# A change to a kernel

A Trainium2 kernel in raw Bass. Each change is traced through the code before it is run; then its result is given, and at the end why.

## The inputs

From the reference program:

~~~python
D_MODEL = 1024
BATCH = 1
SEQ = 1024
DEPTH = 1
HEAD_DIM = 64
N_HEADS = 4
BRANCH_W = N_HEADS * HEAD_DIM
N_BRANCH = 4
Q_BLOCK = 128
CMP_BLOCK = 32
SEL_BLOCK = 64
SEL_TOPK = 16
NSA_WINDOW = 512
SWA_WINDOW = 128
SWA_KV_HEADS = 2
RET_CHUNK = 128
RMS_EPS = 1e-6
LN_EPS = 1e-5
NEG_INF = -1e30
TINY = 1e-30
FORCED_SCORE = 1e4
IN_WIDTHS = (
    BRANCH_W, 6 * HEAD_DIM, 3 * N_HEADS, BRANCH_W,
    BRANCH_W, SWA_KV_HEADS * HEAD_DIM, SWA_KV_HEADS * HEAD_DIM, BRANCH_W,
    BRANCH_W, BRANCH_W, BRANCH_W, BRANCH_W,
    BRANCH_W, BRANCH_W, BRANCH_W, BRANCH_W,
)
IN_W = sum(IN_WIDTHS)
IN_OFFSETS = tuple(int(v) for v in np.cumsum(IN_WIDTHS)[:-1])
DEPTH_2 = 2
N_EVEN = (DEPTH_2 + 1) // 2
N_ODD = DEPTH_2 // 2
W_A = D_MODEL
CONV_K = 31
A_GROUPS = 8
H_B = 4
DQK_B = D_MODEL // (2 * H_B)
DV_B = D_MODEL // H_B
W_B = H_B * DV_B
CHUNK = 64
H_C = 8
QK_NOPE = 128
QK_ROPE = 64
V_HEAD = 128
Q_LORA = 3 * D_MODEL // 8
KV_LORA = D_MODEL // 4
W_C = H_C * V_HEAD
def setup_inputs(seed=0):
    out = dict(first_inputs(seed))
    for name, value in second_inputs(seed + 1).items():
        if name != "x":
            out[name + "_2"] = value
    return out
def setup_inputs(seed=0):
    import zlib
    import numpy as np
    out = dict(_drawn_inputs(seed))
    spreads = {}
    factors = {'cmp_pos': 6.573, 'sink': 8.0, 'even_gn_b_2': 4.138, 'odd_g_q_2': 8.0, 'odd_g_kv_2': 6.972}
    for name, (base, spread) in spreads.items():
        noise = np.random.default_rng([zlib.crc32(name.encode()), seed]).standard_normal(out[name].shape)
        drawn = base * np.exp(spread * noise) if base else spread * noise
        out[name] = jnp.asarray(drawn.astype(out[name].dtype))
    for name, factor in factors.items():
        out[name] = (out[name] * factor).astype(out[name].dtype)
    return out
~~~

## The kernel

This version passes the check below. Parts that the changes do not touch are left out, as marked.

~~~python
from contextlib import ExitStack
import numpy as np
import concourse.bass as bass
from concourse import mybir
P = 128
D = 1024
S = 1024
NT = S // P
HALF = 512
BLK = 8
HD = 64
NEG = -1e30
TINY = 1e-30
RMS_EPS = 1e-6
LN_EPS = 1e-5
SLOPES = [2.0 ** (-8.0 * (h + 1) / 4) for h in range(4)]
CONV_K = 31
H_B = 4
# ... lines 19 to 31 left out
STREAM += [(f"lstm{h}", 8) for h in range(H_B)]
STREAM += [("out_b", 8), ("conv", 24), ("out_a", 8)]
STREAM += [("zc", 8), ("lat", 6), ("fin", 8), ("mla", 16), ("out_c", 8), ("dft", 16), ("fd", 2), ("out_d", 4)]
# ... lines 35 to 38 left out
N_CHUNKS = _n
N_CHUNKS_PADDED = N_CHUNKS + N_CHUNKS % 2
# ... lines 41 to 51 stand in the diff
            return ctx.enter_context(nc.semaphore(name))
        H_hi = sb("H_hi", 0, [P, NT, S], F32R)
        H_lo = sb("H_lo", 32, [P, NT, S], F32R)
        w_raw = [sb(f"w_raw{s}", 64 + 4 * s, [P, BLK * P]) for s in range(2)]
        w_hi = [sb(f"w_hi{s}", 72 + 4 * s, [P, BLK * P], F32R) for s in range(2)]
        w_lo = [sb(f"w_lo{s}", 80 + 4 * s, [P, BLK * P], F32R) for s in range(2)]
# ... lines 58 to 62 left out
        cols2 = sb("cols2", 121.5, [P, 96])
        V = 122
# ... lines 65 to 74 left out
        ps = [nc.alloc_psum_tensor(f"ps{i}", [P, 2 * HALF], F32) for i in range(4)]
        w_loaded = [sem(f"w_loaded{s}") for s in range(2)]
        w_copied = sem("w_copied")
        w_split = sem("w_split")
        slot_free = sem("slot_free")
        out_ready = sem("out_ready")
        evac_act = sem("evac_act")
        evac_dve = sem("evac_dve")
# ... lines 83 to 86 left out
        dve_own = sem("dve_own")
        block = ctx.enter_context(nc.Block())
        @block.sync
        def _(sp):
# ... lines 91 to 97 left out
        def _(pool):
# ... lines 99 to 109 left out
        class Count:
# ... lines 111 to 122 left out
            def leave(self, times):
                assert self.n - self.base == self.step, (self.n - self.base, self.step)
                self.n = self.base + self.step * times
                self.var = None
        own = {}
        def link(eng, which, ins):
            c = own[which]
            eng.wait_ge(c.s, c.inc(ins))
# ... lines 131 to 148 left out
        def mm3(pe, out, wh, wl, ah, al, first, last, opens=False):
            mm = pe.matmul(out, wh, ah, start=first, stop=False)
            if opens:
                mm.then_inc(slot_free, 1)
            pe.matmul(out, wh, al, start=False, stop=False)
            return pe.matmul(out, wl, ah, start=False, stop=last)
        def pe_gemm(pe, name, n, kt, hi, lo, k0=0):
            n0, g0, per = CHUNK0[name] if isinstance(name, str) else name, tiles["pe"], BLK // kt
# ... lines 157 to 173 left out
        def each_tile(eng, which, n, body):
            g0 = tiles[which]
            def one(j, par):
                eng.wait_ge(out_ready, g0 + 1 + j)
# ... lines 178 to 180 left out
        def copy_half(eng, which, n, dst):
            def one(j, t):
                if which == "act":
                    eng.activation(dst[:, j, 0:HALF], t[:, 0:HALF], ACT.Copy).then_inc(evac_act, 1)
                else:
                    eng.tensor_copy(dst[:, j, HALF:S], t[:, HALF:S]).then_inc(evac_dve, 1)
            each_tile(eng, which, n, one)
        shared_sems, counts = {}, {}
        def shared(name):
            if name not in shared_sems:
                shared_sems[name] = sem(name)
            return shared_sems[name]
        def since(kind, **adds):
            before = {x: counts.get((kind, x), 0) for x in adds}
            for x, n in adds.items():
                counts[kind, x] = before[x] + n
            return before
# ... lines 198 to 204 stand in the diff
                self.at = since("norm", squared=n, summed=n, rooted=1, scaled=n, hi_done=split, lo_done=split)
            def pe(self, pe):
                for k in range(self.n):
                    pe.wait_ge(self.squared, self.at['squared'] + k + 1)
                    for h in range(2):
                        mm = pe.matmul(ps[0][:, h * HALF:(h + 1) * HALF], self.ones[:],
                                       self.sq[:, k % 2, h * HALF:(h + 1) * HALF], start=k == 0, stop=k == self.n - 1)
                    mm.then_inc(self.summed, 1)
            def act(self, act):
                for k in range(self.n):
                    if k >= 2:
                        act.wait_ge(self.summed, self.at['summed'] + k - 1)
                    act.activation(self.sq[:, k % 2], self.src[:, k], ACT.Square).then_inc(self.squared, 1)
                act.wait_ge(self.summed, self.at['summed'] + self.n)
                act.activation(self.rt[:], ps[0][:], ACT.Sqrt, bias=eps_col(self.eps)).then_inc(self.rooted, 1)
                if self.hi is None:
                    return
                for k in range(self.n):
                    act.wait_ge(self.scaled, self.at['scaled'] + k + 1)
# ... lines 224 to 226 left out
                    act.activation(self.hi[:, k], t, ACT.Copy).then_inc(self.hi_done, 1)
            def dve(self, v):
                v.wait_ge(self.rooted, self.at['rooted'] + 1)
# ... lines 230 to 257 left out
        def eps_col(e):
            return cols[:, eps_cols[e]:eps_cols[e] + 1]
# ... lines 260 to 285 left out
        def dve_mod(v):
# ... lines 287 to 292 left out
            for r in range(2):
                ins = v.tensor_tensor(c_lo[:, :, r], c_sil[:], c_hi[:, :, r].bitcast(F32), ALU.subtract)
# ... lines 295 to 310 left out
        class Soft:
            def __init__(self, name, units, T, PT, st, finish=None, groups=0):
                self.units, self.T, self.PT, self.st, self.finish = units, T, PT, st, finish
                self.s_ready, self.max_done, self.exp_done, self.p_done, self.t_ready, self.pt_done, self.o_ready, \
                    self.o_out = (sem(f"{name}_{x}") for x in ("scores", "max", "exp", "p", "turned", "pt", "o", "oout"))
                self.groups = sum(u["last"] for u in units)
            def pe(self, pe, b=0, gb=0):
                U = self.units
                def scores(j):
                    u = U[j]
                    if j >= 2:
                        pe.wait_ge(self.exp_done if u["rel"] is None else self.max_done, b + j - 1)
                    t = ps[j % 2]
                    for h0 in range(0, u["L"], HALF):
                        h1 = min(u["L"], h0 + HALF)
                        n = len(u["qk"])
                        for x, (q, k) in enumerate(u["qk"]):
                            mm = pe.matmul(t[:, h0:h1], q, k[:, h0:h1], start=x == 0, stop=x == n - 1)
                    mm.then_inc(self.s_ready, 1)
# ... lines 330 to 356 stand in the diff
                    u = U[j]
                    act.wait_ge(self.max_done, b + j + 1)
                    src = ps[j % 2] if u["rel"] is None else self.T[:, j % 3]
                    st = self.st[:, j % 3]
                    if u.get("sink") is not None:
                        act.activation(st[:, 3:4], u["sink"], ACT.Exp, bias=st[:, 0:1])
                    act.activation(self.T[:, j % 3, 0:u["L"]], src[:, 0:u["L"]], ACT.Exp, bias=st[:, 0:1],
                                   scale=u["scale"], accum_out=st[:, 1:2]).then_inc(self.exp_done, 1)
# ... lines 365 to 367 left out
                for j, u in enumerate(U):
                    act.wait_ge(self.t_ready, b + j + 1)
                    w = len(u["v"]) * P
                    act.activation(self.PT[:, j % 2, 0:w], ps[2][:, 0:w], ACT.Copy).then_inc(self.pt_done, 1)
                    if j + 2 < len(U):
                        exp(j + 2)
            def dve(self, v, b=0, gb=0):
                U = self.units
                def top(j):
# ... lines 377 to 379 left out
                    src = ps[j % 2]
                    if u["rel"] is not None:
# ... lines 382 to 384 left out
                        src = T
# ... lines 386 to 389 left out
                    elif u.get("clamp"):
                        v.tensor_scalar(st[:, 0:1], st[:, 2:3], -1e20, -u["scale"], ALU.max, ALU.mult).then_inc(
                            self.max_done, 1)
                    else:
                        v.tensor_scalar(st[:, 0:1], st[:, 2:3], -u["scale"], None, ALU.mult).then_inc(self.max_done, 1)
                def fin(g, u):
                    v.wait_ge(self.o_ready, gb + g + 1)
                    self.finish(v, g, u).then_inc(self.o_out, 1)
# ... lines 398 to 404 stand in the diff
                    if u.get("sink") is not None:
                        link(v, "dve", v.tensor_tensor(st[:, 1:2], st[:, 1:2], st[:, 3:4], ALU.add))
                    if u.get("clamp"):
                        link(v, "dve", v.tensor_scalar(st[:, 1:2], st[:, 1:2], TINY, None, ALU.max))
                    link(v, "dve", v.reciprocal(st[:, 4:5], st[:, 1:2]))
                    if u.get("gate") is not None:
                        v.tensor_scalar(T[:, 0:u["L"]], T[:, 0:u["L"]], st[:, 4:5], u["gate"], ALU.mult,
                                        ALU.mult).then_inc(self.p_done, 1)
                    else:
                        v.tensor_scalar(T[:, 0:u["L"]], T[:, 0:u["L"]], st[:, 4:5], None, ALU.mult).then_inc(
# ... lines 415 to 428 stand in the diff
        rel_sel = sb("rel_sel", X + 20.125, [P, S])
# ... lines 430 to 441 left out
        prepA = sem("prepA")
        gT = proj[:, 7]
        def act_prepA(act):
# ... lines 445 to 451 left out
            act.activation(gT, gT, ACT.Sigmoid).then_inc(prepA, 1)
# ... lines 453 to 497 left out
        def unitsA():
            U = []
            for p in range(2):
                for it in range(NT):
                    for hh in range(2):
# ... lines 503 to 505 left out
                        for br in ("win", "sel", "cmp"):
                            u = dict(scale=HD ** -0.5, slope=SLOPES[h], first=hh == 0 and br == "win",
                                     last=hh == 1 and br == "cmp", start=br == "win", stop=br == "cmp",
# ... lines 509 to 597 left out
        def pe_stick(pe):
# ... lines 599 to 634 left out
            for j in range(N):
                if j + 1 < N:
                    z(j + 1)
                sums(j)
                if j >= 1:
# ... lines 640 to 645 stand in the diff
                link(act, "act", act.activation(E2[:, 0:w], E2[:, 0:w], ACT.Exp))
                act.activation(E2[:, 0:w], E2[:, 0:w], ACT.Ln, bias=1.0).then_inc(stk_e, 1)
# ... lines 648 to 657 left out
        def dve_stick(v):
# ... lines 659 to 664 left out
            def plus(j):
# ... lines 666 to 668 left out
                L, R = Lb[:, j % 2], Ls
# ... lines 670 to 672 left out
                ins = v.tensor_tensor(L[:, 0:P], L[:, 0:P], mask_lt[:], ALU.mult)
                for d in range(1, it + 1):
                    link(v, "dve", ins)
                    if d == 1:
                        ins = v.tensor_copy(R[:, P:2 * P], L[:, 0:P])
                    else:
                        ins = v.tensor_tensor(R[:, d * P:(d + 1) * P], R[:, (d - 1) * P:d * P], L[:, (d - 1) * P:d * P],
                                              ALU.add)
                ins.then_inc(stk_s, 1)
            def fin(g):
                p, it, _ = units4[2 * g]
                v.wait_ge(stk_o, g + 1)
                z = proj[:, 6 + p, it * P:(it + 1) * P]
                v.tensor_tensor(z, ps[3][:, g % 2 * HALF:g % 2 * HALF + P], z, ALU.mult).then_inc(stk_out, 1)
# ... lines 687 to 776 left out
        R = proj
# ... lines 778 to 832 left out
        G_EPOST, G_OPRE, G_OPOST, G_GNG, G_GNB, G_CB, G_HN, G_Q, G_KV, G_BG, G_INV = (
# ... lines 834 to 945 left out
        class Lstm:
# ... lines 947 to 1010 left out
            def dve(self, v):
# ... lines 1012 to 1026 left out
                def outs(it):
                    v.wait_ge(self.o, self.at['o'] + it + 1)
                    c = it % 2 * HALF
                    for d in range(2):
                        ins = v.tensor_scalar(den[:, d:d + 1], ps[2 + d][:, c + 256:c + 257], -1.0,
                                              emm[:, d, it, h:h + 1], ALU.mult, ALU.max)
                    link(v, "dve", ins)
                    for d in range(2):
                        ins = v.tensor_tensor(den[:, 2 + d:3 + d], den[:, d:d + 1], ps[2 + d][:, c + 256:c + 257],
# ... lines 1036 to 1049 left out
            def act(self, act):
# ... lines 1051 to 1053 left out
                act.activation(ss8, ss8, ACT.Sqrt, bias=eps_col(RMS_EPS), scale=1.0 / 256).then_inc(self.t, 1)
# ... lines 1055 to 1059 left out
            def act_f(self, act):
                for x in (0, 2, 1, 3):
                    act.activation(ozs[:, x], OZ[:, x], ACT.Sigmoid).then_inc(self.g, 1)
            def dve_f(self, v):
                h = self.h
                for x in range(2):
                    y = ACC[:, 2 * h + x]
                    v.wait_ge(self.g, self.at['g'] + 2 * x + 2)
                    v.wait_ge(self.f, self.at['f'] + x + 1)
                    link(v, "dve", v.scalar_tensor_tensor(out=y, in0=ps[x][:], scalar=cols2[:, G_HN + 2 * h + x:G_HN + 2 * h + x + 1],
# ... lines 1070 to 1073 left out
        lstm = [Lstm(h) for h in range(H_B)]
        split_b = Split("split_b", ACC, NT, Y_hi, Y_lo)
        Z_hi = sb("Z_hi", 0, [P, NT, S], F32R)
        Z_lo = sb("Z_lo", 32, [P, NT, S], F32R)
# ... lines 1078 to 1087 stand in the diff
        c_s = sb("c_s", W + 32.25, [P, S])
        c_rs = sb("c_rs", W + 36.25, [P, S])
        conv_w = sb("conv_w", W + 40.25, [P, NT, CONV_K + 1])
        ones_c = sb("ones_c", W + 41.5, [P, P])
# ... lines 1092 to 1177 stand in the diff
            def one(j, t):
                v.tensor_tensor(ACC[:, j], ACC[:, j], t[:], ALU.add).then_inc(evac_dve, 1)
            each_tile(v, "dve", n, one)
        xk = sb("xk", V + 24, [P, NT, S])
        norm_ep = Norm("norm_ep", ACC, NT, ones_d, cols2[:, G_EPOST:G_EPOST + 8], into=ACC)
        norm_o = Norm("norm_o", ACC, NT, ones_d, cols2[:, G_OPRE:G_OPRE + 8], hi=H_hi, lo=H_lo)
        back = sem("back")
        back_n = {"act": 0, "dve": 0}
        def act_back(act, src):
# ... lines 1187 to 1195 left out
        class Silu:
            def __init__(self, name, x, n, t):
                self.x, self.n, self.t = x, n, t
                self.sig, self.used = sem(f"{name}_sig"), sem(f"{name}_used")
# ... lines 1200 to 1240 left out
        norm_kv = Norm("norm_kv", L6[:, 3:5], 2, ones_kv, cols2[:, G_KV:G_KV + 2], hi=CK_hi, lo=CK_lo, sq=o_sq, t=o_t,
                       rs=o_rs, rt=o_rt)
# ... lines 1243 to 1296 left out
        def pe_mla(pe):
            n0, g0 = CHUNK0["mla"], tiles["pe"]
            with pe.Fori(0, H_C) as i:
                for o, (ch, b0, kt, hi, lo) in enumerate(((0, 0, 3, CQ_hi, CQ_lo), (0, 3, 3, CQ_hi, CQ_lo),
# ... lines 1301 to 1306 left out
                    for k in range(kt):
                        b = (b0 + k) * P
                        for h in range(2):
                            mm = mm3(pe, ps[(g0 + o) % 2][:, h * HALF:(h + 1) * HALF], w_hi[s][:, b:b + P],
                                     w_lo[s][:, b:b + P], hi[:, k, h * HALF:(h + 1) * HALF],
                                     lo[:, k, h * HALF:(h + 1) * HALF], k == 0, k == kt - 1,
                                     opens=b0 == 0 and k == 0 and h == 0)
# ... lines 1314 to 1335 left out
        def act_mla(act):
            g0 = tiles["act"]
# ... lines 1338 to 1343 left out
        def dve_mla(v):
            g0 = tiles["dve"]
            c = own["dve"]
            r = slice(0, ROPE)
            with v.Fori(0, H_C) as i:
# ... lines 1349 to 1354 left out
                link(v, "dve", v.tensor_tensor(QR[r], rt1[r], rt2[r], ALU.add))
                v.sem_inc(m_qr, 1)
                softM.dve(v, 8 * i, 8 * i)
            c.leave(H_C)
            tiles["dve"] += 4 * H_C
        split_c = Split("split_c", ACC, NT, Z_hi, Z_lo)
# ... lines 1361 to 1367 stand in the diff
        YD_hi = sb("YD_hi", 0, [P, 4, S], F32R)
        YD_lo = sb("YD_lo", 16, [P, 4, S], F32R)
        fu, fu_hi, fu_lo, ft, ft_hi, ft_lo = (sem(x) for x in ("fu", "fu_hi", "fu_lo", "ft", "ft_hi", "ft_lo"))
        def pe_fft1(pe):
            for t in range(NT):
                if t >= 2:
                    pe.wait_ge(fu_lo, t - 1)
                for g in range(4):
                    mm = pe.matmul(ps[t % 2][:, g * 256:(g + 1) * 256], FZ[:, g, t * P:(t + 1) * P], dft_c[:],
# ... lines 1377 to 1385 left out
        def dve_fft1(v):
            for t in range(NT):
                v.wait_ge(fu_hi, t + 1)
                src = ps[t % 2][:].rearrange("p (g x c) -> p x g c", g=4, x=2)
                v.tensor_tensor(uv(UV_lo, t), src, uv(UV_hi, t).bitcast(F32), ALU.subtract).then_inc(fu_lo, 1)
        def pe_dft(pe):
            n0, g0 = CHUNK0["dft"], tiles["pe"]
            with pe.Fori(0, NT // 2) as i:
                for par in range(2):
# ... lines 1395 to 1404 left out
                    mm.then_inc(out_ready, 1)
            tiles["pe"] += NT
        def dve_dft(v):
            def one(j, t):
                v.tensor_copy(FRN[:, j], t[:, 0:HALF]).then_inc(evac_dve, 1)
# ... lines 1410 to 1421 left out
        def dve_ft(v):
            for g in range(4):
                v.wait_ge(ft_hi, g + 1)
                v.tensor_tensor(FT_lo[:, g], ps[g % 2][:], FT_hi[:, g].bitcast(F32), ALU.subtract).then_inc(ft_lo, 1)
        def dve_fd(v):
            def one(j, t):
                v.tensor_tensor(FZ[:, 4 + j], FZ[:, 4 + j], t[:], ALU.mult).then_inc(evac_dve, 1)
# ... lines 1429 to 1443 stand in the diff
            pe_mod(pe)
# ... lines 1445 to 1447 left out
            for b in "ABCD":
                pe_gemm(pe, "proj" + b, PROJ[b], 8, H_hi, H_lo)
# ... lines 1450 to 1468 left out
                pe_gemm(pe, "br" + b, 2, 2, Ya_hi, Ya_lo)
# ... lines 1470 to 1477 stand in the diff
            norm_f.pe(pe)
# ... lines 1479 to 1486 stand in the diff
            end_phase(pe, "pe")
            for l in lstm:
                pe_gemm(pe, CHUNK0[f"lstm{l.h}"], 4, 8, H_hi, H_lo)
# ... lines 1490 to 1494 left out
                pe_gemm(pe, CHUNK0[f"lstm{l.h}"] + 4, 4, 8, H_hi, H_lo)
                end_phase(pe, "pe")
# ... lines 1497 to 1504 stand in the diff
            end_phase(pe, "pe")
# ... lines 1506 to 1509 left out
            end_phase(pe, "pe")
# ... lines 1511 to 1518 stand in the diff
            end_phase(pe, "pe")
            pe_gemm(pe, "fin", 8, 8, H_hi, H_lo)
# ... lines 1521 to 1547 left out
        def _(act):
# ... lines 1549 to 1553 left out
            for b in "ABCD":
# ... lines 1555 to 1575 left out
                copy_half(act, "act", 8, R)
# ... lines 1577 to 1585 stand in the diff
            end_phase(act, "act")
            norm_f.act(act)
# ... lines 1588 to 1596 stand in the diff
            end_phase(act, "act")
            for l in lstm:
# ... lines 1599 to 1606 left out
                l.act_f(act)
# ... lines 1608 to 1616 stand in the diff
            act.wait_ge(aux, aux_n[0])
# ... lines 1618 to 1627 left out
            end_phase(act, "act")
# ... lines 1629 to 1637 stand in the diff
            copy_half(act, "act", 6, L6)
            end_phase(act, "act")
            copy_half(act, "act", 8, FZ)
            load(act, ones_q[:], io["consts"][CI["ones_q"]])
            load(act, ones_kv[:], io["consts"][CI["ones_kv"]])
# ... lines 1643 to 1679 left out
        def _(v):
# ... lines 1681 to 1685 left out
            for b in "ABCD":
# ... lines 1687 to 1711 left out
                end_phase(v, "dve")
                copy_half(v, "dve", 8, R)
# ... lines 1714 to 1721 stand in the diff
            end_phase(v, "dve")
            norm_f.dve(v)
# ... lines 1724 to 1731 stand in the diff
            end_phase(v, "dve")
            for l in lstm:
# ... lines 1734 to 1740 left out
                end_phase(v, "dve")
                l.dve_f(v)
# ... lines 1743 to 1750 stand in the diff
            end_phase(v, "dve")
# ... lines 1752 to 1757 left out
            dve_back(v)
# ... lines 1759 to 1766 stand in the diff
            copy_half(v, "dve", 6, L6)
# ... lines 1768 to 1808 left out
def _dft():
# ... lines 1810 to 1813 left out
    scale = 1.0 / np.sqrt(float(S * P))
# ... lines 1815 to 1931 left out
    io = {n[3:]: nc.dram_tensor(n, a.shape, mybir.dt.from_np(a.dtype), kind="ExternalInput").ap()
          for n, a in arrays.items()}
# ... lines 1934 to 1937 left out
~~~

## The check

Each version is built for the chip and then run in the instruction-level simulator with its race detector on. The run must end, and the outputs must be finite and agree with the reference within bounds. A version can fail by a data race, a semaphore race, a deadlock, NaN or inf, wrong values, a read of memory that it has not written, or a refusal by the build. The simulator fills memory that was never written with NaN and refuses most reads of bytes that still belong to an earlier tile.

## Change 1, to the kernel above

~~~diff
--- before.py
+++ after.py
@@ -41,11 +41,11 @@
 CONST = ["ident", "ones_d", "ones_c", "ones_h", "ones", "sum_neg", "neg", "mask_lt", "neg_ge",
          "cum_f", "cum_b", "neg_f", "neg_b", "rot", "ones_q", "ones_kv"]
 CI = {n: i for i, n in enumerate(CONST)}
-def build(nc, io, out, debug=None):
+def build(nc, io, out):
     ctx = ExitStack()
     with ctx:
         base = (nc.sbuf_base + 63) // 64 * 64
-        n_pairs = (debug or {}).get("chunks", N_CHUNKS_PADDED) // 2
+        n_pairs = N_CHUNKS_PADDED // 2
         def sb(name, kb, shape, dt=F32):
             return nc.alloc_sbuf_tensor_at(name, shape, dt, offset=base + int(kb * 1024))
         def sem(name):
@@ -198,7 +198,9 @@
         class Norm:
             def __init__(self, name, src, n, ones, gcol, eps=RMS_EPS, shift=None, hi=None, lo=None, into=None,
                          sq=n_sq, t=n_t, rt=n_rt, rs=n_rs):
-                self.__dict__.update(locals())
+                self.name, self.src, self.n, self.ones, self.gcol, self.eps, self.shift = (
+                    name, src, n, ones, gcol, eps, shift)
+                self.hi, self.lo, self.into, self.sq, self.t, self.rt, self.rs = hi, lo, into, sq, t, rt, rs
                 self.squared, self.summed, self.rooted, self.scaled, self.hi_done, self.lo_done = (
                     shared(f"norm_{x}") for x in ("squared", "summed", "rooted", "scaled", "hi", "lo"))
                 split = n if hi is not None else 0
@@ -330,27 +332,32 @@
                 scores(0)
                 if len(U) > 1:
                     scores(1)
-                g = 0
+                g = [0]
+                def values(j):
+                    u = U[j]
+                    pe.wait_ge(self.pt_done, b + j + 1)
+                    if u["first"] and g[0] >= 2:
+                        pe.wait_ge(self.o_out, gb + g[0] - 1)
+                    nb = len(u["v"])
+                    for x, vv in enumerate(u["v"]):
+                        kk = vv.shape[0]
+                        mm = pe.matmul(u["o"](g[0]), vv, self.PT[0:kk, j % 2, x * P:(x + 1) * P],
+                                       start=u["start"] and x == 0, stop=u["stop"] and x == nb - 1)
+                    if u["last"]:
+                        mm.then_inc(self.o_ready, 1)
+                        g[0] += 1
                 for j, u in enumerate(U):
+                    if j + 2 < len(U):
+                        scores(j + 2)
                     pe.wait_ge(self.p_done, b + j + 1)
                     if j >= 1:
                         pe.wait_ge(self.pt_done, b + j)
-                    nb = len(u["v"])
-                    for x in range(nb):
+                    for x in range(len(u["v"])):
                         mm = pe.transpose(ps[2][:, x * P:(x + 1) * P], self.T[:, j % 3, x * P:(x + 1) * P], ident[:])
                     mm.then_inc(self.t_ready, 1)
-                    if j + 2 < len(U):
-                        scores(j + 2)
-                    pe.wait_ge(self.pt_done, b + j + 1)
-                    if u["first"] and g >= 2:
-                        pe.wait_ge(self.o_out, gb + g - 1)
-                    for x, vv in enumerate(u["v"]):
-                        kk = vv.shape[0]
-                        mm = pe.matmul(u["o"](g), vv, self.PT[0:kk, j % 2, x * P:(x + 1) * P],
-                                       start=u["start"] and x == 0, stop=u["stop"] and x == nb - 1)
-                    if u["last"]:
-                        mm.then_inc(self.o_ready, 1)
-                        g += 1
+                    if j >= 1:
+                        values(j - 1)
+                values(len(U) - 1)
             def act(self, act, b=0):
                 U = self.units
                 def exp(j):
@@ -398,7 +405,7 @@
                 top(0)
                 if len(U) > 1:
                     top(1)
-                g, late = 0, None
+                g, late = 0, []
                 for j, u in enumerate(U):
                     st, T = self.st[:, j % 3], self.T[:, j % 3]
                     v.wait_ge(self.exp_done, b + j + 1)
@@ -415,14 +422,13 @@
                             self.p_done, 1)
                     if j + 2 < len(U):
                         top(j + 2)
-                    if late is not None:
-                        fin(*late)
-                        late = None
+                    if late and late[0][0] <= j - 2:
+                        fin(*late.pop(0)[1:])
                     if u["last"]:
-                        late = (g, u)
+                        late.append((j, g, u))
                         g += 1
-                if late is not None:
-                    fin(*late)
+                for _, x, u in late:
+                    fin(x, u)
         T3 = sb("T3", X, [P, 3, S])
         PT2 = sb("PT2", X + 12, [P, 2, S])
         st3 = sb("st3", X + 20, [P, 3, 8])
@@ -640,6 +646,7 @@
                     pv(j - 1)
             pv(N - 1)
         def act_stick(act):
+            act.preload_act_table_set("natural_log_exp_and_others")
             def soft(j):
                 w = (units4[j][1] + 1) * P
                 act.wait_ge(stk_c, j + 1)
@@ -1078,10 +1085,10 @@
         ya = sb("ya", V, [P, NT, S])
         W = V + 32
         Uc = sb("Uc", W, [P, S + 32])
-        cacc = sb("cacc", W + 4.25, [P, S])
+        cacc = [sb("cacc0", W + 4.25, [P, S]), sb("cacc1", W + 42, [P, S])]
         c_sg = sb("c_sg", W + 8.25, [P, S])
         c_sz = sb("c_sz", W + 12.25, [P, S])
-        c_zs = sb("c_zs", W + 16.25, [P, S])
+        c_zs = [sb("c_zs0", W + 16.25, [P, S]), sb("c_zs1", W + 46, [P, S])]
         c_sq = sb("c_sq", W + 20.25, [P, S])
         c_rt = sb("c_rt", W + 24.25, [P, S])
         c_v = sb("c_v", W + 28.25, [P, S])
@@ -1092,86 +1099,113 @@
         conv_in, gn_s = sem("conv_in"), sem("gn_s")
         def act_conv(act):
             g0 = tiles["act"]
-            def sig(c):
+            def gate(c):
                 g = g0 + 3 * c
                 act.wait_ge(out_ready, g + 1)
                 if c:
                     act.wait_ge(conv_in, c)
                 act.activation(c_sg[:], ps[g % 2][:], ACT.Sigmoid).then_inc(evac_act, 1)
                 act.drain().then_inc(evac_act, 1)
+            def zgate(c):
+                g = g0 + 3 * c
                 act.wait_ge(out_ready, g + 3)
                 act.activation(c_sz[:], ps[(g + 2) % 2][:], ACT.Sigmoid).then_inc(evac_act, 1)
-            sig(0)
-            for c in range(NT):
+            gate(0)
+            zgate(0)
+            for c in range(NT + 1):
+                b = 7 * (c - 1)
+                if c:
+                    act.wait_ge(gn_s, b + 3)
+                    act.activation(c_sq[:], cacc[(c - 1) % 2][:], ACT.Square).then_inc(gn_s, 1)
                 if c + 1 < NT:
-                    sig(c + 1)
-                b = 7 * c
-                act.wait_ge(gn_s, b + 3)
-                act.activation(c_sq[:], cacc[:], ACT.Square).then_inc(gn_s, 1)
-                act.wait_ge(gn_s, b + 5)
-                act.activation(c_rt[:], ps[3][:], ACT.Sqrt, bias=eps_col(LN_EPS)).then_inc(gn_s, 1)
-                act.wait_ge(gn_s, b + 7)
-                link(act, "act", act.activation(c_v[:], cacc[:], ACT.Identity, scale=cols2[:, G_GNG + c:G_GNG + c + 1],
-                                                bias=cols2[:, G_GNB + c:G_GNB + c + 1]))
-                act.activation(c_s[:], c_v[:], ACT.Sigmoid).then_inc(gn_v, 1)
+                    gate(c + 1)
+                if c:
+                    act.wait_ge(gn_s, b + 5)
+                    act.activation(c_rt[:], ps[3][:], ACT.Sqrt, bias=eps_col(LN_EPS)).then_inc(gn_s, 1)
+                    act.wait_ge(gn_s, b + 7)
+                    x = c - 1
+                    link(act, "act", act.activation(c_v[:], cacc[x % 2][:], ACT.Identity,
+                                                    scale=cols2[:, G_GNG + x:G_GNG + x + 1],
+                                                    bias=cols2[:, G_GNB + x:G_GNB + x + 1]))
+                    act.activation(c_s[:], c_v[:], ACT.Sigmoid).then_inc(gn_v, 1)
+                if c + 1 < NT:
+                    zgate(c + 1)
             tiles["act"] += 24
         gn_v = sem("gn_v")
         def pe_conv(pe):
             n0, g0 = CHUNK0["conv"], tiles["pe"]
-            def products(c):
-                for o in range(3):
-                    n, g = n0 + 3 * c + o, g0 + 3 * c + o
-                    s, t = n % 2, ps[g % 2]
-                    pe.wait_ge(w_split, n + 1)
-                    pe.wait_ge(evac_act, g + 1)
-                    pe.wait_ge(evac_dve, g + 1)
-                    for k in range(NT):
-                        for h in range(2):
-                            mm = mm3(pe, t[:, h * HALF:(h + 1) * HALF], w_hi[s][:, k * P:(k + 1) * P],
-                                     w_lo[s][:, k * P:(k + 1) * P], H_hi[:, k, h * HALF:(h + 1) * HALF],
-                                     H_lo[:, k, h * HALF:(h + 1) * HALF], k == 0, k == NT - 1, opens=k == 0 and h == 0)
-                    mm.then_inc(out_ready, 1)
-            products(0)
-            for c in range(NT):
+            def product(c, o):
+                n, g = n0 + 3 * c + o, g0 + 3 * c + o
+                s, t = n % 2, ps[g % 2]
+                pe.wait_ge(w_split, n + 1)
+                pe.wait_ge(evac_act, g + 1)
+                pe.wait_ge(evac_dve, g + 1)
+                for k in range(NT):
+                    for h in range(2):
+                        mm = mm3(pe, t[:, h * HALF:(h + 1) * HALF], w_hi[s][:, k * P:(k + 1) * P],
+                                 w_lo[s][:, k * P:(k + 1) * P], H_hi[:, k, h * HALF:(h + 1) * HALF],
+                                 H_lo[:, k, h * HALF:(h + 1) * HALF], k == 0, k == NT - 1, opens=k == 0 and h == 0)
+                mm.then_inc(out_ready, 1)
+            def mean(c, src, x, at):
+                pe.wait_ge(gn_s, 7 * c + at)
+                for h in range(2):
+                    mm = pe.matmul(ps[2 + x][:, h * HALF:(h + 1) * HALF], ones_c[:], src[:, h * HALF:(h + 1) * HALF],
+                                   start=True, stop=True)
+                mm.then_inc(gn_s, 1)
+            for o in range(3):
+                product(0, o)
+            for c in range(NT + 1):
+                if c:
+                    mean(c - 1, cacc[(c - 1) % 2], 0, 1)
                 if c + 1 < NT:
-                    products(c + 1)
-                for x, (src, at) in enumerate(((cacc, 1), (c_sq, 4))):
-                    pe.wait_ge(gn_s, 7 * c + at)
-                    for h in range(2):
-                        mm = pe.matmul(ps[2 + x][:, h * HALF:(h + 1) * HALF], ones_c[:], src[:, h * HALF:(h + 1) * HALF],
-                                       start=True, stop=True)
-                    mm.then_inc(gn_s, 1)
+                    product(c + 1, 0)
+                if c:
+                    mean(c - 1, c_sq, 1, 4)
+                if c + 1 < NT:
+                    product(c + 1, 1)
+                    product(c + 1, 2)
             tiles["pe"] += 24
         def dve_conv(v):
             g0 = tiles["dve"]
             link(v, "dve", v.memset(Uc[:], 0.0))
             v.sem_inc(evac_dve, 1)
+            def centre(c):
+                v.wait_ge(gn_s, 7 * c + 2)
+                v.tensor_tensor(cacc[c % 2][:], cacc[c % 2][:], ps[2][:], ALU.subtract).then_inc(gn_s, 1)
+            def scale(c):
+                v.wait_ge(gn_s, 7 * c + 6)
+                link(v, "dve", v.reciprocal(c_rs[:], c_rt[:]))
+                v.tensor_tensor(cacc[c % 2][:], cacc[c % 2][:], c_rs[:], ALU.mult).then_inc(gn_s, 1)
+            def leave(c):
+                v.wait_ge(gn_v, c + 1)
+                link(v, "dve", v.tensor_tensor(ya[:, c], c_v[:], c_s[:], ALU.mult))
+                v.tensor_tensor(ya[:, c], ya[:, c], c_zs[c % 2][:], ALU.mult)
+            between = {4: centre, 18: scale, 26: leave}
             for c in range(NT):
                 g = g0 + 3 * c
                 v.wait_ge(evac_act, g + 3)
                 v.wait_ge(out_ready, g + 2)
+                if c:
+                    v.wait_ge(gn_s, 7 * c - 6)
                 v.tensor_tensor(Uc[:, 15:15 + S], ps[(g + 1) % 2][:], c_sg[:], ALU.mult).then_inc(evac_dve, 1)
                 v.wait_ge(evac_act, g + 5)
-                v.tensor_tensor(c_zs[:], ps[(g + 2) % 2][:], c_sz[:], ALU.mult).then_inc(evac_dve, 1)
+                v.tensor_tensor(c_zs[c % 2][:], ps[(g + 2) % 2][:], c_sz[:], ALU.mult).then_inc(evac_dve, 1)
                 v.wait_ge(evac_dve, g + 5)
                 v.sem_inc(conv_in, 1)
                 if c < NT - 1:
                     v.sem_inc(evac_dve, 1)
-                ins = v.tensor_scalar(cacc[:], Uc[:, 0:S], conv_w[:, c, 0:1], cols2[:, G_CB + c:G_CB + c + 1],
+                acc = cacc[c % 2]
+                ins = v.tensor_scalar(acc[:], Uc[:, 0:S], conv_w[:, c, 0:1], cols2[:, G_CB + c:G_CB + c + 1],
                                       ALU.mult, ALU.add)
                 for k in range(1, CONV_K):
                     link(v, "dve", ins)
-                    ins = v.scalar_tensor_tensor(out=cacc[:], in0=Uc[:, k:k + S], scalar=conv_w[:, c, k:k + 1],
-                                                 in1=cacc[:], op0=ALU.mult, op1=ALU.add)
+                    if c and k in between:
+                        between[k](c - 1)
+                    ins = v.scalar_tensor_tensor(out=acc[:], in0=Uc[:, k:k + S], scalar=conv_w[:, c, k:k + 1],
+                                                 in1=acc[:], op0=ALU.mult, op1=ALU.add)
                 ins.then_inc(gn_s, 1)
-                v.wait_ge(gn_s, 7 * c + 2)
-                v.tensor_tensor(cacc[:], cacc[:], ps[2][:], ALU.subtract).then_inc(gn_s, 1)
-                v.wait_ge(gn_s, 7 * c + 6)
-                link(v, "dve", v.reciprocal(c_rs[:], c_rt[:]))
-                v.tensor_tensor(cacc[:], cacc[:], c_rs[:], ALU.mult).then_inc(gn_s, 1)
-                v.wait_ge(gn_v, c + 1)
-                link(v, "dve", v.tensor_tensor(ya[:, c], c_v[:], c_s[:], ALU.mult))
-                link(v, "dve", v.tensor_tensor(ya[:, c], ya[:, c], c_zs[:], ALU.mult))
+            for step in (centre, scale, leave):
+                step(NT - 1)
             tiles["dve"] += 24
         split_a = Split("split_a", ya, NT, Z_hi, Z_lo)
         def dve_add(v, n):
@@ -1361,7 +1395,7 @@
         silu_d = Silu("silu_d", FZ[:, 4:8], 4, o_sq)
         UV_hi = sb("UV_hi", 0, [P, 16, HALF], F32R)
         UV_lo = sb("UV_lo", 32, [P, 16, HALF], F32R)
-        dft_c = sb("dft_c", V + 52, [P, 2 * P])[:] if False else sb("dft_c", V + 48.5, [P, 2 * P])
+        dft_c = sb("dft_c", V + 48.5, [P, 2 * P])
         FRN = sb("FRN", V, [P, NT, HALF])
         FT_hi = sb("FT_hi", V + 16, [P, 4, S], F32R)
         FT_lo = sb("FT_lo", V + 32, [P, 4, S], F32R)
@@ -1429,15 +1463,6 @@
             each_tile(v, "dve", 4, one)
         split_d = Split("split_d", FZ[:, 4:8], 4, YD_hi, YD_lo)
         stored = sem("stored")
-        stop = (debug or {}).get("stop", "")
-        done = sem("out_stored")
-        def dump(act):
-            n = 0
-            for name, t in (debug or {}).get("dump", lambda l: [])(locs).items():
-                act.dma_start(debug["outs"][name], t).then_inc(done, 16)
-                n += 16
-            act.wait_ge(done, n)
-        locs = dict(locals())
         @block.tensor
         def _(pe):
             pe.sem_inc(slot_free, 1)
@@ -1470,8 +1495,6 @@
                 end_phase(pe, "pe")
                 pe_gemm(pe, "merge" + b, 8, 8, H_hi, H_lo)
                 end_phase(pe, "pe")
-                if stop == b:
-                    return
             end_phase(pe, "pe")
             pe_gemm(pe, "out1", 8, 8, Y_hi, Y_lo)
             end_phase(pe, "pe")
@@ -1479,8 +1502,6 @@
             end_phase(pe, "pe")
             norm_e.pe(pe)
             end_phase(pe, "pe")
-            if stop == "block1":
-                return
             pe_gemm(pe, "gates", 1, 8, H_hi, H_lo)
             end_phase(pe, "pe")
             pe_gates(pe)
@@ -1497,8 +1518,6 @@
                 l.pe_f(pe)
                 end_phase(pe, "pe")
             end_phase(pe, "pe")
-            if stop == "lstm":
-                return
             pe_gemm(pe, "out_b", 8, 8, Y_hi, Y_lo)
             end_phase(pe, "pe")
             pe_conv(pe)
@@ -1511,8 +1530,6 @@
             end_phase(pe, "pe")
             norm_o.pe(pe)
             end_phase(pe, "pe")
-            if stop == "even":
-                return
             pe_gemm(pe, "zc", 8, 8, H_hi, H_lo)
             end_phase(pe, "pe")
             pe_gemm(pe, "lat", 6, 8, H_hi, H_lo)
@@ -1577,9 +1594,6 @@
                 end_phase(act, "act")
                 act_merge(act)
                 end_phase(act, "act")
-                if stop == b:
-                    dump(act)
-                    return
             merged.act(act)
             end_phase(act, "act")
             act_out1(act)
@@ -1588,9 +1602,6 @@
             end_phase(act, "act")
             norm_e.act(act)
             end_phase(act, "act")
-            if stop == "block1":
-                dump(act)
-                return
             copy_half(act, "act", 1, gT2)
             end_phase(act, "act")
             act_gates(act)
@@ -1608,9 +1619,6 @@
                 end_phase(act, "act")
             split_b.act(act)
             end_phase(act, "act")
-            if stop == "lstm":
-                dump(act)
-                return
             copy_half(act, "act", 8, ACC)
             load(act, conv_w[:], io["conv_w"])
             load(act, ones_c[:], io["consts"][CI["ones_c"]])
@@ -1629,9 +1637,6 @@
             norm_o.act(act)
             keep(act, keep2)
             end_phase(act, "act")
-            if stop == "even":
-                dump(act)
-                return
             copy_half(act, "act", 8, ACC)
             end_phase(act, "act")
             silu_c.act(act)
@@ -1714,8 +1719,6 @@
                 end_phase(v, "dve")
                 dve_merge(v, b == "A")
                 end_phase(v, "dve")
-                if stop == b:
-                    return
             merged.dve(v)
             end_phase(v, "dve")
             dve_out1(v)
@@ -1724,8 +1727,6 @@
             end_phase(v, "dve")
             norm_e.dve(v)
             end_phase(v, "dve")
-            if stop == "block1":
-                return
             copy_half(v, "dve", 1, gT2)
             end_phase(v, "dve")
             dve_gates(v)
@@ -1743,8 +1744,6 @@
                 end_phase(v, "dve")
             split_b.dve(v)
             end_phase(v, "dve")
-            if stop == "lstm":
-                return
             copy_half(v, "dve", 8, ACC)
             end_phase(v, "dve")
             dve_conv(v)
@@ -1759,8 +1758,6 @@
             end_phase(v, "dve")
             norm_o.dve(v)
             end_phase(v, "dve")
-            if stop == "even":
-                return
             copy_half(v, "dve", 8, ACC)
             end_phase(v, "dve")
             silu_c.dve(v)
~~~

### Trace

1. The hunks, in order.
 - `build`: `debug` goes; `n_pairs = N_CHUNKS_PADDED // 2`.
 - `Norm.__init__`: `locals()` becomes explicit attributes.
 - `Soft.pe`: `scores(j + 2)` moves ahead of the transposes of j; the value product lags one unit. Touches ps[0..3], T, PT, `p_done`, `pt_done`, `o_out`.
 - `Soft.dve`: `late` is a list; `fin` runs two units later.
 - `act_stick`: a table preload.
 - Conv buffers: `cacc` and `c_zs` doubled, at W+42 and W+46.
 - `act_conv`, `pe_conv`, `dve_conv`: norm of chunk c-1 interleaved with chunk c, over `gn_s`, `gn_v`, `conv_in`, `evac_*`, ps[0..3].
 - `dft_c` loses a dead branch; `stop`, `dump`, `done` and `locs` go.

2. `Norm`. Printed uses are `squared, summed, rooted, scaled, src, sq, ones, rt, eps, hi`; each is assigned. The parameters `gcol, shift, lo, into, t, rs, name` are assigned as well, so every argument `locals()` held survives.

3. Soft, score banks. Does the earlier `scores(j + 2)` overwrite ps[j%2] too soon? Inside, the wait is `b + (j+2) - 1 = b + j + 1`, on exp or max of unit j. With no `rel`, exp j has read the bank. With `rel`, the maximum follows the move into T, since `src = T`. The selector tests the new unit's `rel`, not that of unit j. Formerly `p_done >= b+j+1` came first and covered a mixed list. The lines setting `rel` are left out, so whether a list mixes them is unseen; a uniform list closes by the printed wait.

4. Soft, T with three slots. `top(j + 2)` may write slot (j+2)%3 = (j-1)%3, read by the transposes of j-1. PE order is now scores(2), T(0), scores(3), T(1), V(0), scores(4), T(2), V(1). For j=2, top(4) waits for scores(4), issued after T(1), which reads slot 1 = 4%3. Matmuls complete in program order, as the Trainium skill's TensorE page states, so `s_ready` for unit 4 covers T(1). ACT's exp(4) waits `t_ready` for unit 2, later still. Tight, but ordered.

5. Soft, PT and ps[2]. Copy j into PT[j%2] waits `t_ready >= b+j+1`; the transposes of j follow values(j-2), the last reader of that slot. Transpose j waits `pt_done >= b+j`, so copy j-1 has left ps[2]. The last `values` waits for the final copy. Both close.

6. Soft, deadlock over `o_out`? The hardest case is one unit per group, as the eight counts per head in `softM.dve(v, 8 * i, 8 * i)` suggest. At PE iteration j-1, values(j-2) waits for `o_out >= gb+j-3`, so fin(j-4) must run. That is DVE iteration j-2, after top(j). top(j) needs scores(j), issued in PE iteration j-2, earlier. fin(j-4) needs values(j-4), in PE iteration j-3. With j=6: values(4) needs fin(2), in DVE iteration 4 after top(6); scores(6) was issued in PE iteration 4. No cycle. One pop per trip matches one append, and the tail loop drains the remainder. Larger groups only slacken this.

7. Does the later `fin` meet overwritten `st`? At its old place top(j+3) had already reused slot j%3, so a read there would already have been spoiled. The delay introduces no new overwrite of that slot.

8. Preload: exp and ln share `natural_log_exp_and_others` by the Trainium skill's ScalarE page, and the preload touches no data buffer. Whether the builder has the method is unseen.

9. Conv space. W=154; `ones_c` is at W+41.5 for 512 bytes, ending at W+42. `cacc1` is 196 to 200 KiB, `c_zs1` 200 to 204. In bytes 204*1024 = 208896 past `base`; 208 KiB is 212992, leaving 4096 for `base` if the scratch is outside it. If `base` contains a 16 KiB scratch, the end is 225280 of 229376. `sbuf_base` is unseen; nothing printed exceeds either limit. `conv_w` ends at W+41.25, so no conv buffer overlaps.

10. Conv tile counts. PE's `evac >= g+1` for tile g fits counters starting two above the tile number, which DVE's own wait confirms: g+2, the initial inc to g+3, then Uc g+4 and z g+5, matching `wait_ge(evac_dve, g + 5)`. ACT: gate g+3, drain g+4, zgate g+5. DVE's waits g+3 and g+5 fit. After chunk 7 both end at g0+26 = g0+24+2.

11. Conv progress, first trips. PE makes tiles 0, 1, 2; tile 2 needs gate(0). DVE fills Uc and `c_zs[0]`, `conv_in` 1. PE makes tile 3 (evac g0+4) and tile 4 (g0+5). Tile 5 needs gate(1) at g0+6; gate(1) needs tile 3 and `conv_in` 1. zgate(1) needs tile 5. All can run.
 At c=1: conv 0 ends, `gn_s`=1; mean makes 2; PE makes tile 6, which needs only gate(1)'s drain and Uc of chunk 1. DVE at k=4 centres, 3; ACT squares, 4, then gate(2) on tile 6 and `conv_in` 2. PE's second mean gives 5, sqrt 6, scale at k=18 gives 7, `gn_v` 1, leave at k=26. Tile 8 needs gate(2), already ahead; zgate(2) needs tile 8. No cycle.
 Middle, c=4: mean(3) waits 22, conv 4 starts at `gn_s >= 22`, scale ends at 28, conv 4 ends at 29. Last, c=8: mean(7) waits 50, the trailing centre, scale and leave reach 56; ACT's extra trip runs without a gate.

12. `gn_s` as a shared count: can conv c's increment 7c+1 pass scale(c-1)'s 7c? Both are on DVE, scale at k=18 before k=30, and each other step waits on its predecessor's value. One chain, so no wait is met by the wrong increment.

13. Buffer reuse in conv. Uc rewrite waits `7c - 6 = 7(c-1)+1`, the last tap. `cacc[c%2]` at c+2: leave(c) waited `gn_v`, after the linked Identity read. `c_v`/`c_s` for c+1 wait `gn_s` 7(c+1)+7, after leave(c)'s linked read. `c_sg` and `c_sz` are guarded by `conv_in`; zgate(c+1) follows gate(c+1) on ACT. `c_sq`, `c_rt`, ps[2] and ps[3] are rewritten only after the chain has passed their readers.

14. The second multiply in `leave` lost its link. Its product `ya[:, c]` is read only after the phase, and `c_zs[c%2]` is rewritten after four more linked taps on DVE. For chunk 7 nothing follows except `end_phase`, whose body is left out. `dve_add` also ends without a consumer's wait on `evac_dve` and leaves ACC to the next phase, which suggests that `end_phase` waits for completion.

15. Removed names: the printed uses of `stop`, `dump` and `debug` go together on all three engines, and each return disappears with its counterpart; no printed use remains.

16. Forecast: a pass. The riskiest new access is top(j+2) writing T's slot of unit j-1, closed by `s_ready` following that unit's transposes in PE order. Residual doubts are the unseen `rel` lists, `sbuf_base` and `end_phase`, none a demonstrated fault.

Verdict before the run: it passes the check (chance of passing: 81 in 100).

### Result

The version passed the check.

## Why change 1 passed

A near version failed with a data race:

~~~text
RaceCondition: Single-core race (core 0)
WRITE(Uc_194) without proper synchronization with prior op READ(Uc_194) which is DVE instruction #1765, but this WRITE is only synchronized with DVE instructions through #1764.
[cut]
~~~

From that version to this one (the hunks that bear on the fault; 19 others are left out):

~~~diff
--- before.py
+++ after.py
@@ -1181,4 +1186,6 @@
                 v.wait_ge(evac_act, g + 3)
                 v.wait_ge(out_ready, g + 2)
+                if c:
+                    v.wait_ge(gn_s, 7 * c - 6)
                 v.tensor_tensor(Uc[:, 15:15 + S], ps[(g + 1) % 2][:], c_sg[:], ALU.mult).then_inc(evac_dve, 1)
                 v.wait_ge(evac_act, g + 5)
~~~

The weakest place is the reuse of the single buffer `Uc`. In the old kernel, `v.wait_ge(gn_s, 7 * c + 2)` and the norm steps followed the taps in the same trip. DVE therefore waited, through PE's mean, for the last tap before rewriting `Uc`. Now `centre` for chunk c-1 runs at tap 4 of chunk c, after that rewrite.

The last tap reads `Uc` and only does `ins.then_inc(gn_s, 1)`; `link` covers the taps before it. Its count is 7(c-1)+1 = 7c-6, exactly what the new `v.wait_ge(gn_s, 7 * c - 6)` asks: 1 before chunk 1's write and 43 before chunk 7's write.

The near version lacks that wait. Its message has a `Uc` write ordered only through DVE #1764 while the reader is #1765, one instruction too few. The pair is likely chunk 0's final tap and chunk 1's product with `c_sg`. The message decides the checker's rule: program order on DVE does not order this write after that read. The Trainium skill's Vector page warns that the drain does not make same-engine read-after-write safe; it does not settle this write-after-read, and no run shows it on a chip.

The trace in hindsight. The forecast was right. Step 13 decided it: "`Uc` rewrite waits `7c - 6 = 7(c-1)+1`, the last tap" is the wait the near run lacked, though step 16 named T's slot as the riskiest access.

Step 2 is false: "Printed uses are `squared, summed, rooted, scaled, src, sq, ones, rt, eps, hi`" leaves out `self.n`, `self.at` and `self.hi_done`; all three are assigned, so its conclusion stands.

Steps 3, 8, 9 and 14 rested on left-out lines or a guess: the `rel` lists, the preload method, `sbuf_base` and `end_phase`. The pass settles these for the simulator and build only.

To carry over. When pipelining moves a block with its waits into the next trip, check each single buffer that the next trip's compute instructions rewrite: the rewrite needs a wait that covers the last reader, by its own increment or through a later step, or, where reader and rewrite are compute instructions on the same engine, at least an explicit drain between them.
